# A change to a kernel

A Trainium2 kernel in raw Bass. Each change is traced through the code before it is run; then its result is given, and at the end why.

## The inputs

From the reference program:

~~~python
D_MODEL = 1024
BATCH = 1
SEQ = 512
DEPTH = 1
CHUNK = 64
Q_BLOCK = 2 * CHUNK
MIX_WIDTH = D_MODEL
POOL_WIDTH = MIX_WIDTH // 2
POOL_WINDOWS = (2, 4, 8, 16)
POOL_GROUP = POOL_WIDTH // len(POOL_WINDOWS)
ATTN_WIDTH = MIX_WIDTH - POOL_WIDTH
ATTN_HEADS = 8
HEAD_DIM = ATTN_WIDTH // ATTN_HEADS
IN_WIDTH = POOL_WIDTH + 3 * ATTN_WIDTH + ATTN_HEADS
PEER_HEADS = 8
PEER_KEYS = 128
PEER_EXPERTS = PEER_KEYS * PEER_KEYS
PEER_QUERY = 256
PEER_TOPK = 16
PEER_TOKEN_BLOCK = 128
EPS = 1e-6
kernel_name = "hybrid_pool_fox_peer_block"
_drawn_inputs = setup_inputs
def setup_inputs(seed: int = 0) -> dict:
    key = jax.random.key(seed)
    ks = jax.random.split(key, 16)
    f32 = jnp.float32
    nrm = lambda k, shape, s: jax.random.normal(k, shape, f32) * s
    return {
        "x": jax.random.normal(ks[0], (BATCH, SEQ, D_MODEL), f32),
        "norm1_g": 1.0 + nrm(ks[1], (DEPTH, D_MODEL), 0.02),
        "w_in": nrm(ks[2], (DEPTH, D_MODEL, IN_WIDTH), D_MODEL ** -0.5),
        "b_forget": jax.random.uniform(ks[3], (DEPTH, ATTN_HEADS), f32, 1.0, 4.0),
        "q_norm_g": 1.0 + nrm(ks[4], (DEPTH, ATTN_HEADS, HEAD_DIM), 0.02),
        "k_norm_g": 1.0 + nrm(ks[5], (DEPTH, ATTN_HEADS, HEAD_DIM), 0.02),
        "w_pool": nrm(ks[6], (DEPTH, len(POOL_WINDOWS), POOL_GROUP, POOL_GROUP), POOL_GROUP ** -0.5),
        "pool_scale": 1.0 + nrm(ks[7], (DEPTH, POOL_WIDTH), 0.02),
        "w_out": nrm(ks[8], (DEPTH, MIX_WIDTH, D_MODEL), MIX_WIDTH ** -0.5),
        "norm2_g": 1.0 + nrm(ks[9], (DEPTH, D_MODEL), 0.02),
        "w_query": nrm(ks[10], (DEPTH, D_MODEL, PEER_HEADS * PEER_QUERY), D_MODEL ** -0.5),
        "peer_sub_keys": nrm(ks[11], (DEPTH, 2, PEER_KEYS, PEER_QUERY // 2), (PEER_QUERY // 2) ** -0.5),
        "expert_u": nrm(ks[12], (DEPTH, PEER_EXPERTS, D_MODEL), D_MODEL ** -0.5),
        "expert_v": nrm(ks[13], (DEPTH, PEER_EXPERTS, D_MODEL), PEER_HEADS ** -0.5),
    }
def setup_inputs(seed=0):
    import zlib
    import numpy as np
    out = dict(_drawn_inputs(seed))
    spreads = {}
    factors = {'q_norm_g': 17.762, 'k_norm_g': 17.301, 'pool_scale': 8.341, 'norm2_g': 12.949}
    for name, (base, spread) in spreads.items():
        noise = np.random.default_rng([zlib.crc32(name.encode()), seed]).standard_normal(out[name].shape)
        drawn = base * np.exp(spread * noise) if base else spread * noise
        out[name] = __import__('jax').numpy.asarray(drawn.astype(out[name].dtype))
    for name, factor in factors.items():
        out[name] = (out[name] * factor).astype(out[name].dtype)
    return out
~~~

## The kernel

This version passes the check below. Parts that the changes do not touch are left out, as marked.

~~~python
import concourse.bass as bass
from concourse import mybir
from contextlib import ExitStack
F32 = mybir.dt.float32
F32R = mybir.dt.float32r
U32 = mybir.dt.uint32
BF16 = mybir.dt.bfloat16
ALU = mybir.AluOpType
ACT = mybir.ActivationFunctionType
AX = mybir.AxisListType
P = 128
T = 512
D = 1024
KD = D // P
TB = T // P
HEADS, DH = 8, 64
WINDOWS = (2, 4, 8, 16)
PH = 8
TOPK = 16
NKEY = 128
NCH = 128
PAD = 16
EPS = 1e-6
LOWEST = -3.0e38
VALUES = (0, 1, 2, 3)
F_W, F_LOW = 4, 32
QK_W = tuple(range(5, 13))
POOL_W, OUT_W, EARLY_W = 13, 17, 25
UP_EARLY = 4
NQ = 2 * PH
QUERY_W = EARLY_W + UP_EARLY
UP_W = QUERY_W + NQ
V_W = UP_W + NCH - UP_EARLY
END_W = V_W + NCH
RAW, SPLIT = 3, 4
FIRST = P
DT = T - FIRST
DB = DT // P
ROWS = 8
PICKS = PH * TOPK
FEW = 32
AT = DT - FEW
DOTS = FEW + PICKS
GROUP = 4
GROUPS = DT // GROUP
HALF = 64
HALVES = DT // HALF
KEPT = 2
SENT = HALVES - KEPT
HALF_GROUPS = HALF // GROUP
QUAD = 4
QUADS = NCH // QUAD
LOADS = 3
VRAW = 7
UNITS = ((3, 0), (0, 0), (3, 1), (0, 1), (1, 0), (1, 1), (2, 0), (2, 1))
DOTS_OF = {(0, 1): (0, 0, 1, 1), (1, 0): (3, 2, 3, 2), (1, 1): (3, 2, 3, 2), (2, 0): (3, 2, 3, 2),
           (2, 1): (0, 0, 3, 3)}
UPS_RETR, UPS_SOFT, UPS_GATE = 58, 6, 48
UP_SOFT = UP_EARLY + UPS_RETR
UP_GATE = UP_SOFT + UPS_SOFT
UP_REST = UP_GATE + UPS_GATE
CHUNK_GROUPS = GROUPS // UPS_GATE
TAIL_W = UP_W + UP_REST - UP_EARLY
UPS_FEW = 50
MOVE_UP, FEW_GELU = 8, 52
ROWS_W, ROWS_AGAIN = 11, 56
DOTS_RETR = FEW + 6
DOTS_WAIT, DOTS_SOFT = 5, 11
DOTS_GATE = DOTS_RETR + DOTS_SOFT
GATE_DOTS = 90
DOTS_LATE = 6
SPLITS_ON_POOL = True
PIECES = 8
LINE = 512
LEFT_EDGE = 2176
C_ID, C_MASK, C_IOTA, C_BLOCK, C_ONES, C_CNT = 0, 128, 256, 384, 512, 640
N_CONST = 704
G1, G2, QG, KG, PS, BF = 0, 8, 16, 20, 24, 28
N_VEC = 128
def program(nc, xvT, wst, consts, w_pool, keysT, uT, u, v, out):
    g_dram = nc.dram_tensor("gates_dram", (SENT, P, NCH, HALF), F32, kind="Internal").ap()
    a_dram = nc.dram_tensor("a_dram", (NCH // 2, P, 2, AT), F32, kind="Internal").ap()
    f_dram = nc.dram_tensor("forget_dram", (HEADS, T), F32, kind="Internal").ap()
    v_rows = v.rearrange("c p n -> (c p) n")
    xT = xvT[:, N_VEC:].rearrange("p (k t) -> p k t", t=T)
    ctx = ExitStack()
    with ctx:
        def sb(name, shape, dt=F32, where=ctx, side=None):
            return where.enter_context(nc.sbuf_tensor(name, shape, dt, side=side))
        def sem(name):
            return ctx.enter_context(nc.semaphore(name))
        cst = sb("cst", [P, N_CONST])
        sb("to_line", [P, (-LEFT_EDGE // 4 - N_CONST) % (LINE // 4)])
        keys = sb("keys", [P, 2, NKEY])
        identr = sb("identr", [P, P], F32R)
        edge = ExitStack()
# ... lines 97 to 139 left out
        ups = ExitStack()
        gbuf = sb("gbuf", [P, 2, NCH, HALF], where=ups)
        act_a = sb("act_a", [P, 2, 2, AT], where=ups)
        few = ExitStack()
# ... lines 144 to 147 left out
        picks = sb("picks", [P, PICKS], U32, ups)
        pick_a = sb("pick_a", [P, PICKS], where=ups)
        pick_gate = sb("pick_gate", [P, PICKS], where=ups)
        gates = ExitStack()
        oh = sb("oh", [P, 2, 2, GROUP, P], where=gates)
        sel = sb("sel", [P, 3, TB, PH, TOPK], where=gates)
# ... lines 154 to 160 left out
        retr = ExitStack()
# ... lines 162 to 175 left out
        listed = sb("listed", [P, PICKS], U32, retr)
        moved = sb("moved", [P, FEW], U32, retr)
# ... lines 178 to 180 left out
        low = [ctx.enter_context(nc.psum_tensor(f"bank{i}", [P, T], F32)) for i in range(6)]
        wide = ctx.enter_context(nc.psum_tensor("wide", [P, 2 * T], F32))
        bank = low + [wide[:, 0:T], wide[:, T:2 * T]]
        H_BANKS = (0, 3)
        GP = 2
        SS, PV = 2, 3
        S_BANK, PT_BANK = 4, 6
        GATE_BANK, IOTA_BANK = 4, 5
        LIST_BANK = 2
# ... lines 190 to 228 left out
        few_copied, listed_ready, moved_in = sem("few_copied"), sem("listed_ready"), sem("moved_in")
# ... lines 230 to 232 left out
        picks_ready, rows_t_ready = sem("picks_ready"), sem("rows_t_ready")
# ... lines 234 to 244 left out
        FREE_BANKS = 2
        BLOCKS = {1: (0, 1), 2: (2,), 3: (3,)}
        PIECES_OF = {1: ((0, 0), (0, 1), (1, 1)), 2: ((0, 2), (1, 2), (2, 2)), 3: ((0, 3), (1, 3), (2, 3), (3, 3))}
# ... lines 248 to 262 left out
        def sums(i):
            return [(5, "ss", i), (6, "norm", i)]
# ... lines 265 to 273 left out
        def kind(n):
            return ("f" if n == F_W else "v" if n in VALUES else "qk" if n in QK_W else "pool" if n < OUT_W
                    else "out")
        def z_of(n):
            return QK_W.index(n) if n in QK_W else n - POOL_W + len(QK_W)
        def bank_of(n):
            return n % 2
        def taken(n):
            return {"f": (f_taken, 1), "out": (x1_ready, n - OUT_W + 1)}.get(kind(n)) or (zc_ready, z_of(n) + 1)
        BEGUN, LEFT = (4, 5, 6), (0, 1, 7, 2, 3)
        SQ_QK, SQ_OUT = KD, 2 * KD
        POOL_HI = tuple(range(QK_W[4] + 3, OUT_W + 3)) if SPLITS_ON_POOL else ()
        def made_hi(n):
            return n + 1 - sum(m <= n for m in POOL_HI)
        def block_of(c, b, o):
            return 2 * TB * c + 2 * b + o
        def turned(c, r, o):
            return 6 * c + 2 * (r - 1) + o + 1
        def saved(c, r, o):
            return 8 * c + (2 * (o + 1) if r == 1 else 2 * r + o + 1)
        def a_of(j):
            return act_a[:, (j // 2) % 2, j % 2, :]
        def done_up(j):
            return j - UP_EARLY + NQ + 1
        def by_dve(n):
            return (n - V_W) % QUAD == QUAD - 1 if n >= V_W else n >= TAIL_W and (n - TAIL_W) % 2 == 1
        def low_done(n):
            return v_lo if by_dve(n) else w_lo, sum(by_dve(m) == by_dve(n) for m in range(n + 1))
        def raw_of(n):
            s = (n - V_W) % VRAW
            return raw[:, n % RAW, :] if n < V_W else raw[:, (V_W + s) % RAW, :] if s < RAW else xraw[:, s - RAW, :]
        def landed(n):
            c = n - V_W
            return (raw_in[n % RAW], 16 * (n // RAW + 1)) if n < V_W else (v_in[c % VRAW], 16 * (c // VRAW + 1))
        def rows_after(n):
            c, gate, rest = n - UP_W, UP_GATE - UP_EARLY, UP_REST - UP_EARLY
            before = FEW + ROWS
            first = before + 2 * (gate - ROWS_AGAIN)
            tail = DOTS - first - GATE_DOTS
            retr = [j for j in range(first) if c == (ROWS_W + j if j < before else ROWS_AGAIN + (j - before) // 2)]
            gates = [first + i for i in range(GATE_DOTS) if c == gate + i * UPS_GATE // GATE_DOTS]
            last = [first + GATE_DOTS + i for i in range(tail) if c == rest + i * (NCH - UP_REST - 1) // tail]
            downs = [DOTS + i for i in range(PICKS) if n == (V_W + i - 2 if i >= ROWS else V_W - 2 + i // 2)]
            return retr + gates + last + downs
        def row_in_x(k):
            return (in_x[k // 2] if k else in_row), 16
        def few_gates(q):
            return gbuf[:, KEPT - 1, QUAD * q:QUAD * q + QUAD, HALF - FEW:HALF]
        block = ctx.enter_context(nc.Block())
        @block.sync
        def _(sp):
            def load_x(i):
                sp.dma_start(x[:, 2 * i:2 * i + 2, :], xT[:, 2 * i:2 * i + 2, :]).then_inc(in_x[i], 16)
            def load_first():
                sp.dma_start(raw[:, 0, 0:T], wst[0][:, 0:T]).then_inc(in_half, 16)
                sp.dma_start(xv[:, 0:N_VEC + T], xvT[:, 0:N_VEC + T]).then_inc(in_row, 16)
                sp.dma_start(raw[:, 0, T:], wst[0][:, T:]).then_inc(raw_in[0], 16)
                sp.dma_start(x[:, 1, :], xT[:, 1, :]).then_inc(in_x[0], 16)
                load_x(1)
            def load_quad(q):
                s, chunks = q % LOADS, slice(QUAD * q, QUAD * q + QUAD)
                if q == 0:
                    sp.wait_ge(oh_used, GROUPS)
                    for half in range(2):
                        sp.wait_ge(gp_stored[half], 16 * PIECES * (SENT // 2))
                elif q < LOADS:
                    sp.wait_ge(w_used, V_W)
# ... lines 341 to 348 left out
            def weights(n):
                if n < EARLY_W:
                    return wst[n]
                if n < QUERY_W:
                    return uT[n - EARLY_W]
                if n < UP_W:
                    return wst[EARLY_W + n - QUERY_W]
                return uT[UP_EARLY + n - UP_W] if n < V_W else v[n - V_W]
# ... lines 357 to 388 left out
        def _(pool):
            for n in range(END_W):
                if n == 0:
                    pool.wait_ge(half_hi, 1)
                    pool.tensor_tensor(wl[:, 0, 0:T], raw[:, 0, 0:T], wh[:, 0, 0:T].bitcast(F32), ALU.subtract)\
                        .then_inc(half_lo, 1)
                    pool.wait_ge(half_lo, 1)
                    pool.wait_ge(early_lo, 1)
                    pool.sem_inc(w_lo, 1)
                elif n == 1:
                    pool.wait_ge(early_lo, 3)
                    pool.sem_inc(w_lo, 1)
                elif n == F_W:
                    of_raw, of_hi, of_lo = (a[:, s, :].rearrange("p (k m) -> p k m", k=KD)
                                            for a, s in ((raw, n % RAW), (wh, n % SPLIT), (wl, n % SPLIT)))
                    heads = slice(F_LOW, F_LOW + HEADS)
                    pool.wait_ge(w_hi, made_hi(n))
                    pool.tensor_copy(of_lo[:, :, 0:HEADS], of_hi[:, :, heads].bitcast(F32)).then_inc(f_split, 1)
                    pool.wait_ge(f_split, 1)
                    pool.tensor_tensor(of_lo[:, :, heads], of_raw[:, :, heads], of_hi[:, :, heads].bitcast(F32),
                                       ALU.subtract).then_inc(w_lo, 1)
                elif not by_dve(n):
                    if n in POOL_HI:
                        c, r = POOL_HI.index(n) // 2, 1 + POOL_HI.index(n) % 2
                        if c < 3:
                            pool.wait_ge(p_scaled, block_of(c, BLOCKS[r][-1], 1) + 1)
                        else:
                            pool.wait_ge(zc_used, 8 + 2 * r)
                        pool.wait_ge(*landed(n))
                        pool.wait_ge(w_used, n - SPLIT + 1)
                        pool.tensor_copy(wh[:, n % SPLIT, :], raw_of(n)).then_inc(pool_split, 1)
                        pool.wait_ge(pool_split, POOL_HI.index(n) + 1)
                    else:
                        pool.wait_ge(w_hi, made_hi(n))
                    pool.tensor_tensor(wl[:, n % SPLIT, :], raw_of(n), wh[:, n % SPLIT, :].bitcast(F32),
                                       ALU.subtract).then_inc(w_lo, 1)
                for j in rows_after(n):
                    if j == 0:
                        pool.wait_ge(moved_in, 16 * (P // FEW))
                        pool.wait_ge(rows_t_ready, 1)
                    elif j == FEW:
                        pool.wait_ge(picks_ready, 1)
                    if j >= DOTS + ROWS:
                        pool.wait_ge(first_added, j - DOTS - ROWS + 1)
                    elif j >= ROWS:
                        pool.wait_ge(dots_done, j - ROWS + 1)
                    at = moved[:, j:j + 1] if j < FEW else picks[:, (j - FEW) % PICKS:(j - FEW) % PICKS + 1]
                    pool.indirect_dma_start(out=picked[:, j % ROWS, :], out_offset=None, in_=u if j < DOTS else v_rows,
                                            in_offset=bass.IndirectOffsetOnAxis(ap=at, axis=0))\
                        .then_inc(row_in[j % ROWS], 16)
        @block.scalar
        def _(act):
            split = 0
            def hi_to(last):
                nonlocal split
                while split <= min(last, END_W - 1):
                    n, split = split, split + 1
                    if n in POOL_HI:
                        continue
                    act.wait_ge(*landed(n))
                    if n >= SPLIT:
                        act.wait_ge(w_used, n - SPLIT + 1)
                    part = slice(T, D) if n < 2 else slice(0, D)
                    act.activation(wh[:, n % SPLIT, part], raw_of(n)[:, part], ACT.Copy).then_inc(w_hi, 1)
            def square(i, src):
                if i >= 3:
                    act.wait_ge(sq_used, i - 2)
                act.activation(sq[:, i % 3, :], src, ACT.Square).then_inc(sq_ready, 1)
            def forget(h):
                act.dma_start(nf[:, h % 2, :], f_dram[h:h + 1, :].broadcast_to([P, T])).then_inc(nf_in[h % 2], 16)
            act.preload_act_table_set("natural_log_exp_and_others")
            roots = 0
            for what, i in in_turn:
# ... lines 462 to 479 left out
                elif what == "proj":
# ... lines 481 to 483 left out
                    if kind(n) == "f":
# ... lines 485 to 493 left out
                        act.preload_act_table_set("natural_log_exp_and_others")
                    elif kind(n) in ("qk", "pool"):
                        z = z_of(n)
                        act.wait_ge(w_used, n + 1)
# ... lines 498 to 578 left out
                        act.activation(hh[:, k, :], bank[H_BANKS[k % 2]][:, :], ACT.Copy).then_inc(h_hi, 1)
                if what == "early":
                    for j in range(UP_EARLY):
                        act.wait_ge(early_scaled, j + 1)
                        act.activation(a_of(j), bank[S_BANK + j][:, 0:AT], ACT.Gelu).then_inc(early_done, 1)
                        hi_to(EARLY_W + j + SPLIT)
                        if j % 2:
                            act.wait_ge(early_done, j + 1)
                            act.dma_start(a_dram[j // 2], act_a[:, j // 2, :, :]).then_inc(a_out[j // 2], 16)
            act.wait_ge(in_consts, 16)
            act.activation(identr[:, :], ident, ACT.Copy).then_inc(identr_ready, 1)
            act.sem_inc(gp_used, FREE_BANKS)
            act.wait_ge(h_lo, KD)
            for whole, part in ((hh, few_h), (hl, few_l)):
                act.activation(part.rearrange("p k (q t) -> p k q t", t=FEW),
                               whole[:, :, T - FEW:T].bitcast(F32).unsqueeze(2).broadcast_to([P, KD, P // FEW, FEW]),
                               ACT.Copy).then_inc(few_copied, 1)
            def save_scores(k):
                act.wait_ge(sc_prod, k + 1)
                act.activation(sc[:, k, :, :].rearrange("p b k -> p (b k)"), bank[S_BANK + k % 2][:, :], ACT.Copy)\
                   .then_inc(sc_saved, 1)
            for k in range(NQ):
                n = QUERY_W + k
                act.wait_ge(w_used, n + 1)
                if k >= 2:
                    act.wait_ge(sc_prod, k - 1)
                act.activation(qh[:, k % 2, :], bank[n % 2][:, :], ACT.Copy).then_inc(out_done, 1)
                hi_to(n + SPLIT)
                if k:
                    save_scores(k - 1)
            save_scores(NQ - 1)
            def up(j):
                n = UP_W + j - UP_EARLY
                if j % 2 == 0:
                    act.wait_ge(a_out[(j // 2) % 2], 16 * (j // 4))
                act.wait_ge(w_used, n + 1)
                act.activation(a_of(j), bank[n % 2][:, 0:AT], ACT.Gelu).then_inc(out_done, 1)
                hi_to(n + SPLIT)
                if j % 2:
                    act.wait_ge(out_done, done_up(j))
                    act.dma_start(a_dram[j // 2], act_a[:, (j // 2) % 2, :, :]).then_inc(a_out[(j // 2) % 2], 16)
            for j in range(UP_EARLY, UP_SOFT):
                if j == UP_EARLY + MOVE_UP:
                    act.wait_ge(listed_ready, 1)
                    for q in range(P // FEW):
                        act.dma_start(moved[FEW * q:FEW * (q + 1), :], listed[P - FEW:P, FEW * q:FEW * (q + 1)])\
                           .then_inc(moved_in, 16)
                if j == UP_EARLY + FEW_GELU:
                    act.wait_ge(dots_done, FEW)
                    act.activation(few_a[:, 0, :], few_a[:, 0, :], ACT.Gelu).then_inc(few_gelu, 1)
                up(j)
            act.wait_ge(gd_ready, 1)
            act.activation(ge[:, :, :, :], best[:, :, :, :], ACT.Exp).then_inc(ge_ready, 1)
            for j in range(UP_SOFT, UP_GATE - 1):
                up(j)
            for a in range(2):
                act.wait_ge(tr_ready, a + 1)
                act.activation(slotT[:, a, 0:DT], bank[S_BANK + a][:, 0:DT], ACT.Copy).then_inc(tr_saved, 1)
            act.wait_ge(tr_saved, 2)
            act.activation(bank[IOTA_BANK][:, 0:P], iota, ACT.Copy).then_inc(tr_saved, 1)
            up(UP_GATE - 1)
            act.wait_ge(few_scaled, 1)
            act.activation(slotT[:, 2, 0:DT], bank[GATE_BANK][:, 0:DT], ACT.Copy).then_inc(tr_saved, 1)
            act.wait_ge(tr_saved, 4)
            for j in range(UP_GATE, UP_REST):
                odd = CHUNK_GROUPS * (j - UP_GATE) + 1
                act.wait_ge(oh_equal, odd // 2 + 1)
                for t in range(GROUP):
                    act.activation(oh[:, odd % 2, 0, t, :], oh[:, odd % 2, 0, t, :], ACT.Copy,
                                   scale=slotT[:, 2, GROUP * odd + t:GROUP * odd + t + 1]).then_inc(oh_scaled, 1)
                for g in range(CHUNK_GROUPS * (j - UP_GATE), CHUNK_GROUPS * (j - UP_GATE + 1)):
                    half, at = g // HALF_GROUPS, GROUP * (g % HALF_GROUPS)
                    if at == 0 and half >= 2:
                        act.wait_ge(gp_stored[half % 2], 16 * PIECES * (half // 2))
                    act.wait_ge(oh_used, g + 1)
                    act.activation(gbuf[:, half % 2, :, at:at + GROUP],
                                   bank[GP + g % 2][:, :].rearrange("j (t i) -> j i t", t=GROUP), ACT.Copy)\
                       .then_inc(gp_used, 1)
                up(j)
                full, piece = divmod(CHUNK_GROUPS * (j - UP_GATE + 1) // (HALF_GROUPS // PIECES), PIECES)
                if 1 <= full <= SENT:
                    half, rows = full - 1, slice(piece * NCH // PIECES, (piece + 1) * NCH // PIECES)
                    if piece == 0:
                        act.wait_ge(gp_used, FREE_BANKS + HALF_GROUPS * full)
                    act.dma_start(g_dram[half, :, rows, :], gbuf[:, half % 2, rows, :])\
                       .then_inc(gp_stored[half % 2], 16)
            def weights_hi(q):
                if q >= 2:
                    act.wait_ge(w_used, V_W + QUAD * (q - 1))
                act.activation(Wh[q % 2][:, :, AT:DT], few_gates(q), ACT.Copy).then_inc(W_hi, 1)
                act.wait_ge(wf_ready, 3 * (q + 1))
                act.activation(Wh[q % 2][:, :, 0:AT], wf[q % LOADS][:, :, :], ACT.Copy).then_inc(W_hi, 1)
            for j in range(UP_REST, NCH):
                if j == NCH - 1:
                    weights_hi(0)
                up(j)
            for q in range(1, QUADS):
                hi_to(V_W + QUAD * q)
                weights_hi(q)
                if q == 1:
                    act.wait_ge(dots_done, DOTS)
                    act.activation(pick_a[:, :], pick_a[:, :], ACT.Gelu).then_inc(pick_gelu, 1)
            hi_to(END_W - 1)
# ... lines 682 to 685 left out
        def _(pe):
            def three(dst, ah, al, bh, bl, start, stop):
                pe.matmul(dst, ah, bh, start=start, stop=False)
                pe.matmul(dst, ah, bl, start=False, stop=False)
                return pe.matmul(dst, al, bh, start=False, stop=stop)
            def project(dst, s, right_h, right_l, between=None, order=range(KD), at=slice(0, T), first=0, last=KD - 1):
                for k in order:
                    if between is not None:
                        between(k)
                    done = three(dst, wh[:, s, k * P:(k + 1) * P], wl[:, s, k * P:(k + 1) * P],
                                 right_h[:, k, at], right_l[:, k, at], k == first, k == last)
                if order[-1] == last:
                    done.then_inc(w_used, 1)
            def sum_square(i):
                if i < 2:
                    pe.wait_ge(sq_ready, SQ_QK + i + 1)
                    done = pe.matmul(bank[SS][:, :], block_ones, sq[:, (SQ_QK + i) % 3, :], start=True, stop=True)
                else:
                    pe.wait_ge(blockr_ready, 1)
                    pe.wait_ge(sq_lo, i - 1)
                    pe.matmul(bank[SS][:, :], blockr[:, :], sq_high[:, :], start=True, stop=False)
                    done = pe.matmul(bank[SS][:, :], blockr[:, :], sq_low[:, :], start=False, stop=True)
                done.then_inc(sq_used, 1)
            def sum_all(used):
                pe.wait_ge(sq_used, used)
                pe.matmul(bank[SS][:, :], ones, newt[:, :], start=True, stop=True).then_inc(ss_done, 1)
# ... lines 712 to 715 left out
            def free_bank(n):
                if bank_of(n) in last_in_bank:
                    pe.wait_ge(*taken(last_in_bank[bank_of(n)]))
                last_in_bank[bank_of(n)] = n
            def run(what, i, inner):
# ... lines 721 to 761 left out
                    def between(k):
                        if n == OUT_W and k < 4:
                            pe.wait_ge(pool_lo, k + 1)
                        elif n == OUT_W:
                            pe.wait_ge(att_lo, k - 3)
                        for at, w, j in inner:
                            if at == k:
                                run(w, j, [])
# ... lines 770 to 782 left out
                elif what == "begin":
                    pe.wait_ge(w_lo, i + 1)
                    free_bank(i)
                    project(bank[bank_of(i)][:, :], i % SPLIT, hh, hl,
                            lambda k: pe.wait_ge(att_lo, k - 3), BEGUN, first=BEGUN[0])
                elif what == "ss":
                    pe.wait_ge(col_ready, 2)
# ... lines 790 to 838 left out
                    def first_early(k):
                        if k == KD - 3:
                            sum_all(3 * KD)
                        pe.wait_ge(g_lo, KD + k + 1)
# ... lines 843 to 851 left out
            def rows_to_wide(high, low_, tokens):
                for kk in range(KD):
                    at = slice(kk * P, (kk + 1) * P)
                    pe.matmul(wide[:, at], high[:, kk, tokens], identr[:, :], start=(kk % 4 == 0), stop=False)
                    last = pe.matmul(wide[:, at], low_[:, kk, tokens], identr[:, :], start=False, stop=(kk % 4 == 3))
                last.then_inc(rows_t_ready, 1)
            def scores(k):
                pe.wait_ge(out_done, k + 1)
                pe.wait_ge(early_done, UP_EARLY)
                if k >= 2:
                    pe.wait_ge(sc_saved, k - 1)
                for b in range(TB):
                    last = pe.matmul(bank[S_BANK + k % 2][:, b * P:(b + 1) * P], qh[:, k % 2, b * P:(b + 1) * P],
                                     keys[:, k % 2, :], start=True, stop=True)
                last.then_inc(sc_prod, 1)
# ... lines 867 to 879 left out
            def up(n, static, between=None, low=None):
                if low is None:
                    pe.wait_ge(w_lo, n + 1)
                else:
                    pe.wait_ge(*low)
                pe.wait_ge(out_done, n - (QUERY_W + 1))
                project(bank[static % 2][:, 0:AT], static % SPLIT, hh, hl, between, at=slice(FIRST, FIRST + AT))
            def ups_of(first, count):
                static = UP_W + first - UP_EARLY
                with pe.Fori(0, count // SPLIT) as it:
                    for i in range(SPLIT):
                        up(it * SPLIT + (static + i), static + i)
                for n in range(static + count - count % SPLIT, static + count):
                    up(n, n)
            def turn(a):
                for b in range(DB):
                    last = pe.transpose(bank[S_BANK + a % 2][:, b * P:(b + 1) * P],
                                        sel[:, a, 1 + b, :, :].rearrange("p h k -> p (h k)"), ident)
                last.then_inc(tr_ready, 1)
            def turn_gates(k):
                if k == KD - 1:
                    pe.wait_ge(tr_saved, 1)
                    turn(2)
            ups_of(UP_EARLY, UPS_FEW)
            pe.wait_ge(dots_done, FEW)
            rows_to_wide(hh, hl, slice(0, FIRST))
            ups_of(UP_EARLY + UPS_FEW, UPS_RETR + UPS_SOFT - 1 - UPS_FEW)
# ... lines 907 to 932 left out
            def residual(b, done):
                for half in range(2):
                    for kk in range(4):
                        last = pe.matmul(bank[done + half][:, kk * P:(kk + 1) * P], x[:, 4 * half + kk, b * P:(b + 1) * P],
                                         ident, start=(kk == 0), stop=(b == 0 and kk == 3), is_transpose=True)
                return last
# ... lines 939 to 942 left out
            residual(3, 4)
            pe.wait_ge(dots_done, DOTS)
            residual(0, 6).then_inc(first_init, 1)
            pe.wait_ge(out_done, done_up(NCH - 1))
            residual(1, 0).then_inc(x_free, 1)
            def quad(q, s, last):
# ... lines 949 to 971 left out
        def _(dve):
            count = 0
            def lo_part(i, k, hi_done, lo_done, high, low, whole):
                dve.wait_ge(hi_done, i + 1)
                dve.tensor_tensor(low[:, k, :], whole, high[:, k, :].bitcast(F32), ALU.subtract)\
                   .then_inc(lo_done, 1)
            def step(instruction):
                nonlocal count
                count += 1
                instruction.then_inc(dve_done, 1)
            def fence():
                dve.wait_ge(dve_done, count)
# ... lines 984 to 990 left out
            def add_square(k, i):
                if k:
                    dve.wait_ge(sq_ready, i + 1)
                if k == 1:
                    dve.tensor_tensor(bank[SS][:, :], sq[:, (i - 1) % 3, :], sq[:, i % 3, :], ALU.add).then_inc(sq_used, 2)
                elif k:
                    dve.wait_ge(sq_used, i)
                    dve.tensor_tensor(newt[:, :] if k == KD - 1 else bank[SS][:, :], bank[SS][:, :], sq[:, i % 3, :],
                                      ALU.add).then_inc(sq_used, 1)
            def times_gain(i, g, high, low):
                k = i % KD
                if i % KD >= 2:
                    dve.wait_ge(g_lo, i - 1)
                dve.tensor_scalar(zc[:, k % 2, :], x[:, k, :], vec[:, g + k:g + k + 1], None, ALU.mult)\
                   .then_inc(g_ready, 1)
                add_square(k, k if i < KD else SQ_OUT + k)
                lo_part(i, k, g_hi, g_lo, high, low, zc[:, k % 2, :])
            def low_weights(n, part):
                dve.tensor_tensor(wl[:, n, part], raw[:, n, part], wh[:, n, part].bitcast(F32), ALU.subtract)\
                   .then_inc(early_lo, 1)
            for what, i in in_turn:
# ... lines 1012 to 1034 left out
                if what in ("norm1", "ss", "norm2"):
                    dve.wait_ge(*{"norm1": (ss_done, 1), "ss": (sq_used, SQ_QK + i + 1), "norm2": (ss_done, 2)}[what])
                    fence()
                    if what == "ss":
                        dve.tensor_tensor(bank[SS][:, :], bank[SS][:, :], ev[:, :], ALU.add).then_inc(var_ready, 1)
                    else:
                        if what == "norm1":
                            step(dve.tensor_scalar(ev[:, :], bank[SS][:, :], D * EPS, DH * EPS, ALU.add, ALU.mult))
                            fence()
                        dve.tensor_scalar(bank[SS][:, :], bank[SS][:, :], D * EPS, None, ALU.add).then_inc(var_ready, 1)
                if what in ("norm1", "norm", "norm2"):
                    dve.wait_ge(root_squared, roots + 1)
# ... lines 1047 to 1055 left out
                if what == "norm":
                    n, c = i, i // 2
                    dst, g = (qn, QG) if i % 2 == 0 else (kn, KG)
                    dve.scalar_tensor_tensor(dst[:, c, :], zc[:, n % 2, :], vec[:, g + c:g + c + 1], bank[SS][:, :],
                                             ALU.mult, ALU.mult).then_inc(zc_used, 1)
                    dve.wait_ge(zc_used, i + 1)
                    if n == 0:
# ... lines 1063 to 1070 left out
                elif what == "norm2":
                    for k in range(KD):
# ... lines 1073 to 1076 left out
                        dve.scalar_tensor_tensor(bank[H_BANKS[k % 2]][:, :], x[:, k, :], vec[:, G2 + k:G2 + k + 1], bank[SS][:, :],
                                                 ALU.mult, ALU.mult).then_inc(h_ready, 1)
                        if k:
                            lo_part(k - 1, k - 1, h_hi, h_lo, hh, hl, bank[H_BANKS[(k - 1) % 2]][:, :])
# ... lines 1081 to 1121 left out
                elif what == "mean":
# ... lines 1123 to 1138 left out
                    step(dve.scalar_tensor_tensor(pm[:, :], pad[:, src, PAD:], 1.0 / w, pad[:, 0, PAD:],
                                                  ALU.mult, ALU.subtract))
                    fence()
                    step(dve.tensor_tensor(pm[:, 0:PAD], pad[:, src, PAD:2 * PAD],
                                           cst[:, C_CNT + PAD * g:C_CNT + PAD * (g + 1)], ALU.mult))
                    fence()
                    dve.tensor_tensor(pm[:, 0:PAD], pm[:, 0:PAD], pad[:, 0, PAD:2 * PAD], ALU.subtract)\
                       .then_inc(zc_used, 1)
                elif what == "poolmix":
                    dve.wait_ge(pool_hi, i + 1)
                    dve.scalar_tensor_tensor(hl[:, i, :], bank[SS][:, :], vec[:, PS + i:PS + i + 1],
                                             hh[:, i, :].bitcast(F32), ALU.mult, ALU.subtract).then_inc(pool_lo, 1)
                elif what == "score":
                    c, r = i
# ... lines 1153 to 1159 left out
                    for o in range(2):
                        if r == 1:
                            edge = bank[S_BANK + o][:, :].rearrange("p (g n) -> p g n", g=2)[:, :, 0:P]
                            step(dve.tensor_tensor(edge, edge, mask.unsqueeze(1).broadcast_to([P, 2, P]), ALU.add))
                        else:
                            edge = bank[S_BANK + o][:, r * P:(r + 1) * P]
                            step(dve.tensor_tensor(edge, edge, mask, ALU.add))
                    fence()
                    for b in blocks:
                        at, size = P if b == 1 else 0, (b + 1) * P
                        for o in range(2):
                            dve.tensor_tensor_reduce(pr[:, o, b, 0:size], bank[S_BANK + o][:, at:at + size],
                                                     nf[:, o, 0:size], 1.0, -LOWEST, ALU.add, ALU.min,
                                                     rmin[:, b, o:o + 1]).then_inc(s_masked, 1)
                elif what == "scale":
                    c, r = i
                    first, end = BLOCKS[r][0], BLOCKS[r][-1] + 1
                    dve.wait_ge(e_ready, block_of(c, end - 1, 1) + 1)
                    step(dve.reciprocal(rrec[:, first:end, :], rsum[:, first:end, :]))
                    fence()
                    for b in BLOCKS[r]:
                        size = (b + 1) * P
                        for o in range(2):
                            dve.tensor_scalar(pr[:, o, b, 0:size], pr[:, o, b, 0:size], rrec[:, b, o:o + 1],
                                              None, ALU.mult).then_inc(p_scaled, 1)
                elif what == "pv":
                    dve.wait_ge(att_hi, i + 1)
                    dve.tensor_tensor(hl[:, 4 + i, :], bank[PV][:, :], hh[:, 4 + i, :].bitcast(F32), ALU.subtract)\
                       .then_inc(att_lo, 1)
            def dot(j):
                if j in (0, FEW):
                    dve.wait_ge(rows_t_ready, 1 + j // FEW)
                dve.wait_ge(row_in[j % ROWS], 16 * (j // ROWS + 1))
                if j:
                    dve.wait_ge(dots_done, j)
                dve.scalar_tensor_tensor(picked[:, j % ROWS, :], picked[:, j % ROWS, :], 1.0, wide[:, :], ALU.mult, ALU.mult,
                                         accum_out=few_a[:, 0, j:j + 1] if j < FEW else pick_a[:, j - FEW:j - FEW + 1])\
                   .then_inc(dots_done, 1)
            taken_dots = 0
            def dots_to(n):
                nonlocal taken_dots
                while taken_dots < n:
                    dot(taken_dots)
                    taken_dots += 1
            def retrieve(b, hg, dots):
                point = iter(dots)
                heads = slice(4 * hg, 4 * hg + 4)
                square_ = [P, 4, TOPK, TOPK]
                for grp in range(2):
                    lanes = range(4 * grp, 4 * grp + 4)
                    if b == UNITS[0][0]:
                        dve.wait_ge(sc_saved, 8 * hg + 4 * grp + 4)
                    for n in lanes:
                        step(dve.max(kv[:, n, 0:8], sc[:, 8 * hg + n, b, :]))
                    fence()
                    for n in lanes:
                        step(dve.max_index(ku[:, n, 0:8], kv[:, n, 0:8], sc[:, 8 * hg + n, b, :]))
                        step(dve.match_replace(sc2[:, n % 4, :], kv[:, n, 0:8], sc[:, 8 * hg + n, b, :], LOWEST))
                    fence()
                    for n in lanes:
                        step(dve.max(kv[:, n, 8:16], sc2[:, n % 4, :]))
                    fence()
                    for n in lanes:
                        step(dve.max_index(ku[:, n, 8:16], kv[:, n, 8:16], sc2[:, n % 4, :]))
                    dots_to(taken_dots + next(point))
                fence()
                kv2 = kv[:, :, :].rearrange("p (h a) k -> p h a k", a=2)
                kf2 = kf[:, :, :].rearrange("p (h a) k -> p h a k", a=2)
# ... lines 1228 to 1230 left out
                step(dve.tensor_tensor(cand[:, :, :, :], k0.unsqueeze(3).broadcast_to(square_),
                                       kv2[:, :, 1, :].unsqueeze(2).broadcast_to(square_), ALU.add))
                fence()
                flat = cand[:, :, :, :].rearrange("p h i j -> p h (i j)")
                top = best[:, b, heads, :]
                for i in range(4):
                    step(dve.max(top[:, i, 0:8], flat[:, i, :]))
# ... lines 1238 to 1245 left out
                for i in range(4):
                    step(dve.max_index(pos[:, i, 8:16], top[:, i, 8:16], cand2[:, i, :]))
                dots_to(taken_dots + next(point))
                fence()
                step(dve.tensor_scalar(ab[:, 0], pos[:, :, :], 4, None, ALU.logical_shift_right))
                step(dve.tensor_scalar(ab[:, 1], pos[:, :, :], 15, None, ALU.bitwise_and))
                fence()
                step(dve.tensor_copy(abf[:, :, :, :], ab[:, :, :, :]))
                fence()
                for a in range(2):
                    step(dve.tensor_tensor(hit[:, a], abf[:, a].unsqueeze(3).broadcast_to(square_),
                                           iota[:, 0:TOPK].unsqueeze(1).unsqueeze(1).broadcast_to(square_),
                                           ALU.is_equal))
                fence()
                for a in range(2):
                    step(dve.tensor_tensor(hit[:, a], hit[:, a], kf2[:, :, a, :].unsqueeze(2).broadcast_to(square_),
                                           ALU.mult))
                fence()
                for a in range(2):
                    step(dve.tensor_reduce(sel[:, a, b, heads, :], hit[:, a], AX.X, ALU.add))
                dots_to(taken_dots + next(point))
            def list_picks(b, of):
                fence()
                return dve.scalar_tensor_tensor(of, sel[:, 0, b, :, :].rearrange("p h k -> p (h k)"), float(NKEY),
                                                sel[:, 1, b, :, :].rearrange("p h k -> p (h k)"), ALU.mult, ALU.add)
            for unit in UNITS:
                retrieve(*unit, DOTS_OF.get(unit, (0, 0, 0, 0)))
                if unit == (TB - 1, 1):
                    list_picks(TB - 1, listed[:, :]).then_inc(listed_ready, 1)
                elif unit == (0, 1):
                    list_picks(0, picks[:, :]).then_inc(picks_ready, 1)
            assert taken_dots == DOTS_RETR
            fence()
            narrow = [P, TB * PH, TOPK]
            flat_best, flat_e = (a[:, :, :, :].rearrange("p b h k -> p (b h) k") for a in (best, ge))
            flat_s, flat_r = (a[:, :, :].rearrange("p b h -> p (b h)") for a in (gs, gr))
            step(dve.tensor_copy(flat_s, flat_best[:, :, 0:1].rearrange("p n a -> p (n a)")))
            fence()
            dve.tensor_tensor(flat_best, flat_best, flat_s.unsqueeze(2).broadcast_to(narrow), ALU.subtract)\
               .then_inc(gd_ready, 1)
            dots_to(DOTS_RETR + DOTS_WAIT)
            dve.wait_ge(few_gelu, 1)
            step(dve.transpose(few_a[:, 1, :], few_a[:, 0, :]))
            dve.wait_ge(ge_ready, 1)
            step(dve.tensor_reduce(flat_s, flat_e, AX.X, ALU.add))
            fence()
            step(dve.reciprocal(flat_r, flat_s))
            fence()
            dve.tensor_tensor(sel[:, 2, :, :, :].rearrange("p b h k -> p (b h) k"), flat_e,
                              flat_r.unsqueeze(2).broadcast_to(narrow), ALU.mult).then_inc(sel_ready, 1)
            dots_to(DOTS_GATE)
            dve.wait_ge(sel_ready, 1)
            step(dve.tensor_copy(pick_gate[:, :], sel[:, 2, 0, :, :].rearrange("p h k -> p (h k)")))
            dve.wait_ge(tr_saved, 3)
            for g in range(GROUPS):
                s, at = g % 2, slice(GROUP * g, GROUP * g + GROUP)
                if g >= 2:
                    dve.wait_ge(oh_used, g - 1)
# ... lines 1304 to 1308 left out
                else:
                    step(equal)
                dots_to(DOTS_GATE + (g + 1) * GATE_DOTS // GROUPS)
                if g % 2:
                    continue
                fence()
                if g == 0:
                    dve.wait_ge(tr_ready, 3)
                    few_gate = bank[GATE_BANK][:, AT:DT]
                    dve.tensor_tensor(few_gate, few_gate, few_a[:, 1, :], ALU.mult).then_inc(few_scaled, 1)
                    dve.wait_ge(tr_saved, 4)
                dve.tensor_tensor(oh[:, s, 0], oh[:, s, 0],
                                  bank[GATE_BANK][:, at].unsqueeze(2).broadcast_to([P, GROUP, P]), ALU.mult)\
                   .then_inc(oh_ready, 1)
            def add_row(i):
                j = DOTS + i
                dve.wait_ge(row_in[j % ROWS], 16 * (j // ROWS + 1))
                if i:
                    dve.wait_ge(first_added, i)
                else:
                    dve.wait_ge(pick_gelu, 1)
                    dve.tensor_tensor(pick_a[:, :], pick_a[:, :], pick_gate[:, :], ALU.mult).then_inc(pick_ready, 1)
                    dve.wait_ge(pick_ready, 1)
                    dve.wait_ge(first_init, 1)
                dve.scalar_tensor_tensor(wide[:, :], picked[:, j % ROWS, :], pick_a[:, i:i + 1], wide[:, :],
                                         ALU.mult, ALU.add).then_inc(first_added, 1)
            def split_lo(n):
                dve.wait_ge(w_hi, made_hi(n))
                dve.tensor_tensor(wl[:, n % SPLIT, :], raw_of(n), wh[:, n % SPLIT, :].bitcast(F32), ALU.subtract)\
                   .then_inc(v_lo, 1)
            def sent_product(q):
                s = q % LOADS
                of = wf[s][:, :, 0:SENT * HALF].rearrange("p c (h t) -> p c h t", t=HALF)
                dve.wait_ge(gt_in[s], 16 * (q // LOADS + 1))
                dve.wait_ge(at_in[s], 16 * (q // LOADS + 1))
                dve.tensor_tensor(of, gt[s][:, :, :].rearrange("p h (c t) -> p c h t", c=QUAD), of, ALU.mult)\
                   .then_inc(wf_ready, 1)
            def kept_product(q):
                chunks = slice(QUAD * q, QUAD * q + QUAD)
                for half in range(KEPT):
                    first = (SENT + half) * HALF
                    size = min(HALF, AT - first)
                    of = wf[q % LOADS][:, :, first:first + size]
                    dve.tensor_tensor(of, gbuf[:, half, chunks, 0:size], of, ALU.mult).then_inc(wf_ready, 1)
            def weights_lo(q):
                dve.wait_ge(W_hi, 2 * (q + 1))
                dve.tensor_tensor(Wl[q % 2][:, :, AT:DT], few_gates(q), Wh[q % 2][:, :, AT:DT].bitcast(F32), ALU.subtract)\
                   .then_inc(W_lo, 1)
                dve.wait_ge(wf_ready, 3 * (q + 1))
                dve.tensor_tensor(Wl[q % 2][:, :, 0:AT], wf[q % LOADS][:, :, :], Wh[q % 2][:, :, 0:AT].bitcast(F32),
                                  ALU.subtract).then_inc(W_lo, 1)
# ... lines 1360 to 1371 left out
            for q in range(1, QUADS + 1):
# ... lines 1373 to 1383 left out
                add_row(first + 3)
            dve.wait_ge(first_added, PICKS)
            dve.tensor_copy(y[:, 0:D], wide[:, :]).then_inc(dve_copied, 1)
            for b in range(DB):
                dve.wait_ge(y_done, 2 * b + 1)
                dve.tensor_copy(y[:, (1 + b) * D:(1 + b) * D + T], bank[2 * b][:, :]).then_inc(dve_copied, 1)
_OUT = "out_dram"
def _constants(np):
    c = np.zeros((P, N_CONST), np.float32)
    p = np.arange(P)
    c[:, C_ID:C_ID + P] = np.eye(P)
    c[:, C_MASK:C_MASK + P] = np.where(p[None, :] <= p[:, None], 0.0, 1.0e30)
    c[:, C_IOTA:C_IOTA + P] = p[None, :]
    c[:, C_BLOCK:C_BLOCK + P] = p[:, None] // DH == p[None, :] // DH
    c[:, C_ONES:C_ONES + P] = 1.0
    for g, w in enumerate(WINDOWS):
        c[:, C_CNT + PAD * g:C_CNT + PAD * (g + 1)] = 1.0 / np.minimum(np.arange(PAD) + 1, w)
    return c
def kernel(x, norm1_g, w_in, b_forget, q_norm_g, k_norm_g, w_pool, pool_scale, w_out,
# ... lines 1403 to 1409 left out
    def column_chunks(w):
        n = w.shape[1] // P
        return w.reshape(KD, P, n, P).transpose(2, 1, 0, 3).reshape(n, P, KD * P)
# ... lines 1413 to 1436 left out
    aps = [nc.dram_tensor(n, v.shape, mybir.dt.from_np(v.dtype), kind="ExternalInput").ap() for n, v in ins.items()]
    aps.append(nc.dram_tensor(_OUT, (TB, P, D), F32, kind="ExternalOutput").ap())
# ... lines 1439 to 1442 left out
~~~

## The check

Each version is built for the chip and then run in the instruction-level simulator with its race detector on. The run must end, and the outputs must be finite and agree with the reference within bounds. A version can fail by a data race, a semaphore race, a deadlock, NaN or inf, wrong values, a read of memory that it has not written, or a refusal by the build. The simulator fills memory that was never written with NaN and refuses most reads of bytes that still belong to an earlier tile. The race detector takes semaphore waits and drains, with what follows from them, as order. Queue order serves between TensorE's matmuls and transposes, except in the row-tile case below; on another engine it does not order a compute instruction's write after an earlier compute instruction's read, whatever the distance. It also counts as data races, when nothing orders them, two engines on one PSUM bank and 32-partition quadrant, reads included; two matmuls from different row tiles of one tiling mode into one bank and quadrant; and two Pool instructions in which different Q7 cores both read or both write the same 16 partitions, the cores being counted from each operand's start partition. A wait on an engine's compute instruction covers its earlier compute instructions. Most reads of SBUF or PSUM bytes last written under another tensor's name are refused, padding included.

## Change 1, to the kernel above

~~~diff
--- before.py
+++ after.py
@@ -53,21 +53,21 @@
 LOADS = 3
 VRAW = 7
 UNITS = ((3, 0), (0, 0), (3, 1), (0, 1), (1, 0), (1, 1), (2, 0), (2, 1))
-DOTS_OF = {(0, 1): (0, 0, 1, 1), (1, 0): (3, 2, 3, 2), (1, 1): (3, 2, 3, 2), (2, 0): (3, 2, 3, 2),
-           (2, 1): (0, 0, 3, 3)}
-UPS_RETR, UPS_SOFT, UPS_GATE = 58, 6, 48
+DOTS_OF = {(3, 1): (2, 1, 2, 1), (0, 1): (2, 3, 2, 3), (1, 0): (2, 2, 2, 2), (1, 1): (2, 2, 2, 2),
+           (2, 0): (2, 2, 3, 3), (2, 1): (3, 2, 3, 2)}
+UPS_RETR, UPS_SOFT, UPS_GATE = 60, 6, 48
 UP_SOFT = UP_EARLY + UPS_RETR
 UP_GATE = UP_SOFT + UPS_SOFT
 UP_REST = UP_GATE + UPS_GATE
 CHUNK_GROUPS = GROUPS // UPS_GATE
 TAIL_W = UP_W + UP_REST - UP_EARLY
-UPS_FEW = 50
-MOVE_UP, FEW_GELU = 8, 52
-ROWS_W, ROWS_AGAIN = 11, 56
-DOTS_RETR = FEW + 6
+UPS_FEW = 36
+MOVE_QUERY, MOVE_UP, FEW_GELU = 11, 8, 40
+ROWS_AT, ROWS_AGAIN = (-1, 4, 12), 41
+DOTS_RETR = FEW + 20
 DOTS_WAIT, DOTS_SOFT = 5, 11
 DOTS_GATE = DOTS_RETR + DOTS_SOFT
-GATE_DOTS = 90
+GATE_DOTS, GATE_ROWS = 84, 78
 DOTS_LATE = 6
 SPLITS_ON_POOL = True
 PIECES = 8
@@ -307,12 +307,19 @@
             return (raw_in[n % RAW], 16 * (n // RAW + 1)) if n < V_W else (v_in[c % VRAW], 16 * (c // VRAW + 1))
         def rows_after(n):
             c, gate, rest = n - UP_W, UP_GATE - UP_EARLY, UP_REST - UP_EARLY
-            before = FEW + ROWS
-            first = before + 2 * (gate - ROWS_AGAIN)
-            tail = DOTS - first - GATE_DOTS
-            retr = [j for j in range(first) if c == (ROWS_W + j if j < before else ROWS_AGAIN + (j - before) // 2)]
-            gates = [first + i for i in range(GATE_DOTS) if c == gate + i * UPS_GATE // GATE_DOTS]
-            last = [first + GATE_DOTS + i for i in range(tail) if c == rest + i * (NCH - UP_REST - 1) // tail]
+            first = FEW + ROWS + 4 * (gate - ROWS_AGAIN) // 3
+            tail = DOTS - first - GATE_ROWS
+            def beside(j):
+                if j < ROWS:
+                    return ROWS_AT[0] + j // 2
+                if j < FEW // 2:
+                    return ROWS_AT[1] + j - ROWS
+                if j < FEW + ROWS:
+                    return ROWS_AT[2] + j - FEW // 2
+                return ROWS_AGAIN + 3 * (j - FEW - ROWS) // 4
+            retr = [j for j in range(first) if c == beside(j)]
+            gates = [first + i for i in range(GATE_ROWS) if c == gate + i * UPS_GATE // GATE_ROWS]
+            last = [first + GATE_ROWS + i for i in range(tail) if c == rest + i * (NCH - UP_REST - 1) // tail]
             downs = [DOTS + i for i in range(PICKS) if n == (V_W + i - 2 if i >= ROWS else V_W - 2 + i // 2)]
             return retr + gates + last + downs
         def row_in_x(k):
@@ -423,8 +430,8 @@
                     pool.tensor_tensor(wl[:, n % SPLIT, :], raw_of(n), wh[:, n % SPLIT, :].bitcast(F32),
                                        ALU.subtract).then_inc(w_lo, 1)
                 for j in rows_after(n):
-                    if j == 0:
-                        pool.wait_ge(moved_in, 16 * (P // FEW))
+                    if j in (0, FEW // 2):
+                        pool.wait_ge(moved_in, 16 * (P // FEW) * (1 if j == 0 else 2))
                         pool.wait_ge(rows_t_ready, 1)
                     elif j == FEW:
                         pool.wait_ge(picks_ready, 1)
@@ -597,8 +604,17 @@
                 act.wait_ge(sc_prod, k + 1)
                 act.activation(sc[:, k, :, :].rearrange("p b k -> p (b k)"), bank[S_BANK + k % 2][:, :], ACT.Copy)\
                    .then_inc(sc_saved, 1)
+            def move_list(half):
+                act.wait_ge(listed_ready, half + 1)
+                size = FEW // 2
+                for q in range(P // FEW):
+                    first = PICKS // 2 * half + size * q
+                    act.dma_start(moved[FEW * q:FEW * (q + 1), size * half:size * (half + 1)],
+                                  listed[P - FEW:P, first:first + size]).then_inc(moved_in, 16)
             for k in range(NQ):
                 n = QUERY_W + k
+                if k == MOVE_QUERY:
+                    move_list(0)
                 act.wait_ge(w_used, n + 1)
                 if k >= 2:
                     act.wait_ge(sc_prod, k - 1)
@@ -619,10 +635,7 @@
                     act.dma_start(a_dram[j // 2], act_a[:, (j // 2) % 2, :, :]).then_inc(a_out[(j // 2) % 2], 16)
             for j in range(UP_EARLY, UP_SOFT):
                 if j == UP_EARLY + MOVE_UP:
-                    act.wait_ge(listed_ready, 1)
-                    for q in range(P // FEW):
-                        act.dma_start(moved[FEW * q:FEW * (q + 1), :], listed[P - FEW:P, FEW * q:FEW * (q + 1)])\
-                           .then_inc(moved_in, 16)
+                    move_list(1)
                 if j == UP_EARLY + FEW_GELU:
                     act.wait_ge(dots_done, FEW)
                     act.activation(few_a[:, 0, :], few_a[:, 0, :], ACT.Gelu).then_inc(few_gelu, 1)
@@ -1203,7 +1216,7 @@
                     taken_dots += 1
             def retrieve(b, hg, dots):
                 point = iter(dots)
-                heads = slice(4 * hg, 4 * hg + 4)
+                heads = slice(hg, PH, 2)
                 square_ = [P, 4, TOPK, TOPK]
                 for grp in range(2):
                     lanes = range(4 * grp, 4 * grp + 4)
@@ -1264,16 +1277,18 @@
                 for a in range(2):
                     step(dve.tensor_reduce(sel[:, a, b, heads, :], hit[:, a], AX.X, ALU.add))
                 dots_to(taken_dots + next(point))
-            def list_picks(b, of):
+            def list_picks(b, heads, of):
                 fence()
-                return dve.scalar_tensor_tensor(of, sel[:, 0, b, :, :].rearrange("p h k -> p (h k)"), float(NKEY),
-                                                sel[:, 1, b, :, :].rearrange("p h k -> p (h k)"), ALU.mult, ALU.add)
+                return dve.scalar_tensor_tensor(of.rearrange("p (h k) -> p h k", k=TOPK), sel[:, 0, b, heads, :],
+                                                float(NKEY), sel[:, 1, b, heads, :], ALU.mult, ALU.add)
             for unit in UNITS:
                 retrieve(*unit, DOTS_OF.get(unit, (0, 0, 0, 0)))
-                if unit == (TB - 1, 1):
-                    list_picks(TB - 1, listed[:, :]).then_inc(listed_ready, 1)
+                b, hg = unit
+                if b == TB - 1:
+                    list_picks(b, slice(hg, PH, 2), listed[:, 4 * TOPK * hg:4 * TOPK * (hg + 1)])\
+                        .then_inc(listed_ready, 1)
                 elif unit == (0, 1):
-                    list_picks(0, picks[:, :]).then_inc(picks_ready, 1)
+                    list_picks(0, slice(0, PH), picks[:, :]).then_inc(picks_ready, 1)
             assert taken_dots == DOTS_RETR
             fence()
             narrow = [P, TB * PH, TOPK]
~~~

### Trace

1. Hunks in order.
 - Constants: `DOTS_OF`, `UPS_RETR` 58 to 60, `UPS_FEW` 36, `MOVE_QUERY`, `FEW_GELU` 40, `ROWS_AT`, `ROWS_AGAIN` 41, `DOTS_RETR` 52, `GATE_DOTS` 84, `GATE_ROWS` 78.
 - `rows_after`: which chunk each gathered row j is issued beside, on Pool.
 - Pool: waits on `moved_in` at j = 0 and j = 16.
 - ACT: `move_list(half)`, called in the query loop at k = 11 and in the up loop at j = 12; touches `moved`, `listed`, `listed_ready`, `moved_in`.
 - DVE: `heads = slice(hg, PH, 2)` for `best` and `sel`; `list_picks` by halves into `listed`, whole into `picks`.

2. Constants. `DOTS_OF` sums: 6 + 10 + 8 + 8 + 10 + 10 = 52 = FEW + 20, so `assert taken_dots == DOTS_RETR` holds. UP_SOFT = 64, UP_GATE = 70, UP_REST = 118. `ups_of(4, 36)` makes nine full trips; the second call is `ups_of(40, 29)`, seven trips plus one, ending at j = 68 = UP_GATE - 2. Slot and bank use `static + i`, while the chunk number steps by 4 a trip, so they keep their parity.

3. `rows_after`. gate = 66, rest = 114. first = 40 + 100 // 3 = 73; tail = 160 - 73 - 78 = 9. j = 0..7 fall on c = -1, -1, 0, 0, 1, 1, 2, 2; j = 8..15 on 4..11; j = 16..39 on 12..35; j = 40 on 41; j = 72 on 41 + 96 // 4 = 65. Every row is issued once, in rising order; the tail covers c = 114..122, below V_W (c = 124).

4. Does the head permutation give wrong values? Unit `hg` stores its i-th head at index hg + 2i in both `best` and `sel`, so gates and indices keep the same order, and the sum over heads does not care. `listed` column 64·hg + 16·i + k holds head hg + 2i. `move_list` sends `listed[96+t, 64*half + 16*q + jj]` to `moved[32*q + t, 16*half + jj]`; that is head 2q + half, flat pick 32q + 16·half + jj. After the 32×32 `dve.transpose`, partition 32q + j carries pick 32q + j, the order in which `turn(2)` lays the gates. The values agree.

5. Can the wait `moved_in >= 64` be met by half 1's DMAs? The Trainium skill warns that increments of DMAs in flight on one semaphore mix. ACT issues half 1 before `up(12)`, after `up(11)` waited `w_used` past n = UP_W + 7. PE needed `w_lo` UP_W + 8 for that, which Pool raises only after passing the wait for j = 0 at n = UP_W - 1. So half 1 is issued after the first wait was met, and the count cannot mix.

6. Is there a cycle around the two moves? `listed_ready` 1 follows unit (3, 0), which needs `sc_saved` 8; ACT gives that at k = 8, before k = 11. `listed_ready` 2 follows unit (3, 1), which takes six dots, rows 0..5, issued by c = 1. Before j = 12 ACT needs Pool past c = 6, that is j = 10 with `dots_done` 3; unit (3, 1) gives 6. At c = 12, j = 16 needs `moved_in` 128, which ACT issues before `up(12)`, with no need of that chunk. No cycle here.

7. The second `rows_to_wide` waits `dots_done` 32, met in unit (1, 1) at 24 + 8. Row 31 is at c = 27; PE stops after c = 35. Pool at c = 35, j = 39, needs `dots_done` 32 too. Dot 32 waits `rows_t_ready` 2, after that. This closes. `picks_ready` is needed at c = 28 and follows unit (0, 1), where 16 dots suffice.

8. Now the boundary before the gate phase. Pool's ring has eight slots: `elif j >= ROWS: pool.wait_ge(dots_done, j - ROWS + 1)`. Row j = 71 sits beside c = 41 + 93 // 4 = 64 and needs `dots_done` 64. Row 70 (c = 63) needs 63; row 72 (c = 65) needs 65. How many dots has DVE done by then? DOTS_GATE = 52 + 11 = 63, from `dots_to(DOTS_GATE)`. So Pool passes c = 63 and stops in the rows of c = 64 until dot 63 is done.

9. When does DVE do dot 63? The group loop calls `dots_to(DOTS_GATE + (g + 1) * GATE_DOTS // GROUPS)`. For g = 0 it is 63 + 84 // 96 = 63, no new dot. For g = 1 it is 63 + 168 // 96 = 64. So g = 0 has to finish first. In g = 0, after the fence, come `dve.wait_ge(tr_ready, 3)`, the `few_scaled` product and `dve.wait_ge(tr_saved, 4)`.

10. Who raises `tr_saved` to 4? On ACT: two slot copies and the iota copy make 3; then `up(UP_GATE - 1)`; only then `act.wait_ge(few_scaled, 1)` and the fourth copy. `up(69)` has n = UP_W + 65 and begins with `act.wait_ge(w_used, n + 1)`, so it needs PE's projection of chunk c = 65. The PE helper `up` begins with a wait for the low part; whether through `w_lo` n + 1 or `low_done(n)`, it is `w_lo` UP_W + 66, since `by_dve` is false for every n below TAIL_W.

11. Who raises `w_lo` to UP_W + 66? Pool, with its subtract for n = UP_W + 65. Pool's program puts that after the whole `for j in rows_after(n)` of n = UP_W + 64, where the wait for j = 71 stands. The ring closes: Pool waits for dot 63; DVE waits for `tr_saved` 4 in g = 0; ACT waits for PE's c = 65; PE waits for Pool's split of c = 65. `turn_gates` points the same way: `turn(2)` is run between the k steps of a projection after `ups_of`, whose last chunk is c = 64. Its call is left out, but the ring through `tr_saved` does not need it.

12. Could an earlier dot break the ring? `dots_to` runs to 52 in the units, 57 at DOTS_WAIT, 63 at DOTS_GATE, then g = 0 adds none. Lines 1304 to 1308 are left out, but they sit before the printed `else: step(equal)` and belong to how `equal` is signalled. The old constants: row 53 at c = 62 needed 46 and row 55 at c = 63 needed 48, against DOTS_GATE 49, so Pool could reach the last chunk before the gates. The new rate of 4 rows per 3 chunks issues up to row 72, while the dots stop at 63.

13. Later places, briefly. Row 74 at c = 66 needs 67 dots, reached only after g = 4; this is tight as well, but it comes after the stop. `slice(hg, PH, 2)` is only a stride in a later dim, with partitions still on dim 0, so it is legal for DVE.

14. Weighing. The values and the split move hold. The ring of steps 8 to 11 rests on fixed counts, so it holds on every schedule: the run is expected to stop with Pool in the rows of c = 64 and DVE in group 0, before any output is written.

Verdict before the run: it deadlocks (chance of passing: 4 in 100).

### Result

The version deadlocked.

~~~text
DeadlockException: Deadlock detected!
simulate(): machine quiescent with 8 timeline(s) still parked — deadlock:
  Core 0: PL waits for DVE, DVE waits for ACT, ACT waits for SP, SP waits for PL.
  The program has branches, so an instruction said to be still to come may never run.
  Core 0: PL is stuck at I-1335 (RegisterMove, just before kernel.py:443): dots_done (Sem206) is 57 and must be >= 58. DVE I-9236 (TensorScalarPtr, kernel.py:1208) would add 1, but comes 4 instructions after I-9229, where DVE is stuck; 102 more instructions would add to it.
  Core 0: DVE is stuck at I-9229 (TensorReduce, kernel.py:1305): ge_ready (Sem178) is 0 and must be >= 1. ACT I-3543 (Activation, kernel.py:644) would add 1, but comes 4 instructions after I-3538, where ACT is stuck.
  Core 0: ACT is stuck at I-3538 (EventSemaphore, just before kernel.py:459): raw_in0 (Sem116) is 576 and must be >= 592. SP I-275 (DMACopy, kernel.py:379) would add 16, but SP is stuck at it; 20 more instructions would add to it.
  Core 0: SP is stuck at I-275 (DMACopy, kernel.py:379): w_lo (Sem127) is 105 and must be >= 106. PL I-1338 (TensorTensor, kernel.py:430) would add 1, but comes 2 instructions after I-1335, where PL is stuck; 154 more instructions would add to it.
  Core 0: PE is stuck at I-6707 (RegisterAlu, just before kernel.py:701): w_lo (Sem127) is 105 and must be >= 106. PL I-1338 (TensorTensor, kernel.py:430) would add 1, but comes 2 instructions after I-1335, where PL is stuck; 154 more instructions would add to it.
~~~

## Trying a fix

Pool, in the rows after c = 59 (`w_lo` 105), wants `dots_done` 58 for row 65: 41 + 3*25 // 4 = 59. DVE stopped at DOTS_RETR + DOTS_WAIT = 57, before `ge_ready`. ACT raises that only after `up(UP_SOFT - 1)`, whose `hi_to(108)` wants `raw_in0` 592; SP wants `w_lo` 106, Pool's next split. The new line `return ROWS_AGAIN + 3 * (j - FEW - ROWS) // 4` issues too fast. The same slip at `tr_saved` 4: `up(UP_GATE - 1)` needs the rows through c = 65 passed, with 63 dots. A repair can keep needs at most 57 through c = 59 and 63 through c = 65. A gentler row rate supplies both and leaves the dots; GATE_ROWS takes up the three rows.

~~~diff
--- before.py
+++ after.py
@@ -68,5 +68,5 @@
 DOTS_WAIT, DOTS_SOFT = 5, 11
 DOTS_GATE = DOTS_RETR + DOTS_SOFT
-GATE_DOTS, GATE_ROWS = 84, 78
+GATE_DOTS, GATE_ROWS = 84, 81
 DOTS_LATE = 6
 SPLITS_ON_POOL = True
@@ -308,5 +308,5 @@
         def rows_after(n):
             c, gate, rest = n - UP_W, UP_GATE - UP_EARLY, UP_REST - UP_EARLY
-            first = FEW + ROWS + 4 * (gate - ROWS_AGAIN) // 3
+            first = FEW + ROWS + 6 * (gate - ROWS_AGAIN) // 5
             tail = DOTS - first - GATE_ROWS
             def beside(j):
@@ -317,5 +317,5 @@
                 if j < FEW + ROWS:
                     return ROWS_AT[2] + j - FEW // 2
-                return ROWS_AGAIN + 3 * (j - FEW - ROWS) // 4
+                return ROWS_AGAIN + 5 * (j - FEW - ROWS) // 6
             retr = [j for j in range(first) if c == beside(j)]
             gates = [first + i for i in range(GATE_ROWS) if c == gate + i * UPS_GATE // GATE_ROWS]
~~~

Row 62 becomes the last through c = 59 and needs 55 of 57 dots; row 69 the last through c = 65, needing 62 of 63. first is 70, and 70 + 81 = 151 keeps the nine tail rows. In the gates rows rise by 81/48 a chunk and dots by 84/48, so Pool stays served and DVE is not starved. The risk is the left-out PE gate loop and DVE tail, or a race that the deadlock hid; the counts favour a pass. Chance of passing: 77 in 100.

The patched version passed the check.

The run confirms that the patched version ends with right values in the simulator; it was not run on a chip. The patch cures the fault and adds no wait: the row rate now suits the dots finished. It gives up three of the 73 rows issued before the gate phase, and GATE_ROWS 81 issues them there. The ring at `tr_saved` 4 was not run, and no hunk was tested alone.

## Why change 1 failed

The deciding rule comes from the code: a wait never met blocks its in-order queue. Before change 1, rows 42 and 43, beside c = 57, were the last before the split that ACT's `up(61)` needed (c = 58): they need at most 36 dots, and 43 came before DVE's wait for `ge_ready`. A chip would hang too, as the Trainium skill lists unsatisfiable waits as a cause of hangs.

The trace in hindsight. The outcome was reached by a later ring than the one that stopped the run; step 8 found the true mechanism, rows outpacing dots.

Step 8, "So Pool passes c = 63 and stops in the rows of c = 64", is false: Pool stops after c = 59. The 63 dots lie behind the wait for `ge_ready`, which step 12's list of dots also leaves out.

Step 6, "ACT needs Pool past c = 6, that is j = 10 with `dots_done` 3", puts the need too low: `hi_to` of `up(11)` needs the split of c = 8, so past row 11 at c = 7, needing 4 dots; 6 suffice.

Step 14, "Pool in the rows of c = 64 and DVE in group 0", is false for both: DVE stopped before `ge_ready`.

The ring of steps 9 to 11 was not run. The patched version lacks it: row 69, the last at c = 65, needs 62 of 63 dots.

To carry over. When gathers on a queue that also splits weights are issued sooner, compare each row's `dots_done` need with the dots finished before every DVE wait on ACT, and follow ACT's look-ahead `hi_to` through the reload of the raw slot back to that queue.
